# A change to a kernel

A Trainium2 kernel in Tile for eight cores. Each change is traced through the code before it is run; then its result is given, and at the end why.

## The inputs

From the reference program:

~~~python
D_MODEL = 1024
BATCH = 1
SEQ = 1024
DEPTH = 2
CHUNK = 64
Q_BLOCK = 128
HEAD_DIM = 64
NEG_INF = -1e30
LN_EPS = 1e-5
RMS_EPS = 1e-6
MLA_HEADS = 8
MLA_Q_RANK = 384
MLA_KV_RANK = 256
MLA_NOPE = 64
MLA_ROPE = 32
MLA_V = 64
ROPE_THETA = 10000.0
SWA_HEADS = 8
SWA_KV_HEADS = 2
SWA_WINDOW = 128
SWA_LEFT_CHUNKS = SWA_WINDOW // CHUNK
FOX_HEADS = 8
CK_HEADS = 8
CK_LEFT_CHUNKS = 8
REL_MAX = 256
REL_TABLE = REL_MAX + CHUNK
D_FF = -(-8 * D_MODEL // (3 * 256)) * 256
DEEPNORM_ALPHA = (2 * DEPTH) ** 0.25
DEEPNORM_BETA = (8 * DEPTH) ** -0.25
AB_SPLITS = (MLA_Q_RANK, MLA_KV_RANK, MLA_ROPE, SWA_HEADS * HEAD_DIM, SWA_KV_HEADS * HEAD_DIM, SWA_KV_HEADS * HEAD_DIM)
CD_SPLITS = (FOX_HEADS * HEAD_DIM,) * 3 + (FOX_HEADS,) + (CK_HEADS * HEAD_DIM,) * 3
AB_MIX = MLA_HEADS * MLA_V + SWA_HEADS * HEAD_DIM
CD_MIX = (FOX_HEADS + CK_HEADS) * HEAD_DIM
kernel_name = 'hybrid_chunk_causal_mla_swa_fox_relpos_deepnorm'
_drawn_inputs = setup_float32
def setup_float32(seed: int = 0) -> dict:
    key = jax.random.key(0)
    ks = jax.random.split(key, 20)
    ne, no = (DEPTH + 1) // 2, DEPTH // 2
    f32 = jnp.float32
    def normal(k, shape, scale):
        return jax.random.normal(k, shape, f32) * scale
    def gain(k, shape):
        return 1.0 + normal(k, shape, 0.02)
    return {
        'x': normal(ks[0], (BATCH, SEQ, D_MODEL), 1.0),
        'ab_w_in': normal(ks[1], (ne, D_MODEL, sum(AB_SPLITS)), D_MODEL ** -0.5),
        'ab_q_norm': gain(ks[2], (ne, MLA_Q_RANK)),
        'ab_w_uq': normal(ks[3], (ne, MLA_Q_RANK, MLA_HEADS * (MLA_NOPE + MLA_ROPE)), MLA_Q_RANK ** -0.5),
        'ab_kv_norm': gain(ks[4], (ne, MLA_KV_RANK)),
        'ab_w_ukv': normal(ks[5], (ne, MLA_KV_RANK, MLA_HEADS * (MLA_NOPE + MLA_V)), MLA_KV_RANK ** -0.5),
        'ab_sinks': normal(ks[6], (ne, SWA_HEADS), 0.5),
        'ab_w_out': normal(ks[7], (ne, AB_MIX, D_MODEL), DEEPNORM_BETA * AB_MIX ** -0.5),
        'cd_w_in': normal(ks[8], (no, D_MODEL, sum(CD_SPLITS)), D_MODEL ** -0.5),
        'cd_b_forget': jax.random.uniform(ks[9], (no, FOX_HEADS), dtype=f32, minval=1.0, maxval=5.0),
        'cd_rel_bias': normal(ks[10], (no, REL_TABLE, CK_HEADS), 0.2),
        'cd_w_out': normal(ks[11], (no, CD_MIX, D_MODEL), DEEPNORM_BETA * CD_MIX ** -0.5),
        'ln1_g': gain(ks[12], (DEPTH, D_MODEL)),
        'ln1_b': normal(ks[13], (DEPTH, D_MODEL), 0.02),
        'ffn_w_gate': normal(ks[14], (DEPTH, D_MODEL, D_FF), D_MODEL ** -0.5),
        'ffn_w_up': normal(ks[15], (DEPTH, D_MODEL, D_FF), D_MODEL ** -0.5),
        'ffn_w_down': normal(ks[16], (DEPTH, D_FF, D_MODEL), DEEPNORM_BETA * D_FF ** -0.5),
        'ln2_g': gain(ks[17], (DEPTH, D_MODEL)),
        'ln2_b': normal(ks[18], (DEPTH, D_MODEL), 0.02),
    }
def setup_float32(seed=0):
    import zlib
    import numpy as np
    out = dict(_drawn_inputs(seed))
    spreads = {}
    factors = {'ab_q_norm': 8.0, 'ab_kv_norm': 8.0, 'ab_sinks': 74.785, 'cd_rel_bias': 8.0}
    for name, (base, spread) in spreads.items():
        noise = np.random.default_rng([zlib.crc32(name.encode()), seed]).standard_normal(out[name].shape)
        drawn = base * np.exp(spread * noise) if base else spread * noise
        out[name] = jnp.asarray(drawn.astype(out[name].dtype))
    for name, factor in factors.items():
        out[name] = (out[name] * factor).astype(out[name].dtype)
    return out
def setup_inputs():
    return {k: jnp.asarray(v).astype(jnp.bfloat16) for k, v in setup_float32(0).items()}
~~~

## The kernel

This version passes the check below. Parts that the changes do not touch are left out, as marked.

~~~python
import numpy as np
import ml_dtypes
from concourse import bass, mybir
from concourse.masks import make_identity
from concourse.replica_groups import CoreAddress, get_dma_mask_from_physical, logical_to_physical_core_id
BF = mybir.dt.bfloat16
F32 = mybir.dt.float32
FH = mybir.dt.float16
ACT = mybir.ActivationFunctionType
ALU = mybir.AluOpType
AX = mybir.AxisListType
NEG = -1e30
ALPHA = float(4 ** 0.25)
ALL8 = ("core_a", "core_b", "hbm")
GROUPS = [list(range(8))]
def input_shard_spec():
    return {
        "x": (None, ALL8, None),
        "ab_sinks": (None, ALL8),
        "cd_b_forget": (None, ALL8),
        "cd_rel_bias": (None, None, ALL8),
    }
def _bf(a):
    return np.ascontiguousarray(np.asarray(a, np.float32).astype(ml_dtypes.bfloat16))
def _f32(a):
    return np.ascontiguousarray(np.asarray(a, np.float32))
# ... lines 27 to 51 left out
def kernel(tc, ins, outs):
# ... lines 53 to 59 left out
    cscr = nc.dram_tensor("c_scr", [1024], F32)
    fscr = nc.dram_tensor("rel_scr", [768], BF)
    pid = nc.sync.partition_id()
    from contextlib import ExitStack, nullcontext
    es = ExitStack()
    with es:
        cst = es.enter_context(tc.sbuf_pool(name="cst", bufs=1))
# ... lines 67 to 69 left out
        wk = es.enter_context(tc.sbuf_pool(name="wk", bufs=2))
        ps = es.enter_context(tc.psum_pool(name="ps", bufs=2))
        def psA():
            return ps.tile([128, 1024], F32, name="psA", tag="A")
        def psB():
            return ps.tile([128, 512], F32, name="psB", tag="B")
        def psC():
            return ps.tile([128, 512], F32, name="psC", tag="C")
        def psBb():
            return ps.tile([128, 8, 128], BF, name="psBb", tag="B")
        def psBh():
            return ps.tile([128, 8, 128], FH, name="psBh", tag="B")
        def psCh():
            return ps.tile([128, 8, 128], FH, name="psCh", tag="C")
        def warm(n, p=None):
            p = psA()[:, 0:512] if p is None else p
            for _ in range(n):
                tc.keep_in_program_order(nc.tensor.matmul(p, ident[:], wsrc[:], start=True, stop=True))
        def gate(inst, ev):
            tc.add_manual_dep(inst.ins, ev.ins.name, mybir.DependencyInfo(mybir.DependencyClass.Sync, mybir.DependencyReason.DATA), reason="load after send")
        def load(dst, src, ev=None):
            d = nc.sync.dma_start(out=dst, in_=src)
            if ev is not None:
                gate(d, ev)
            return d
        def load_wout(src, ev):
            t = wp.tile([128, 8, 1024], BF, name="wo", tag="wo")
            v = src.rearrange("(two r p) f -> two p r f", two=2, p=64)
            load(t[0:64], v[0], ev)
            return t, lambda e: load(t[64:128], v[1], e)
        def load_gu(layer, ev):
            t = wp.tile([128, 8, 512], BF, name="wgu", tag="wgu")
            for i, nm in enumerate(("ffn_w_gate", "ffn_w_up")):
                load(t[:, :, 256 * i:256 * i + 256], ins[nm][layer].rearrange("(k p) f -> p k f", p=128)[:, :, bass.ds(pid * 256, 256)], ev)
            return t
        def load_gul(layer, evs, t=None, h0=0, sel=(0, 1)):
            if t is None:
                t = wp.tile([128, 8, 1536], BF, name="wgul", tag="wgul")
            for h, ev in enumerate(evs, h0):
                for i in sel:
                    nm = ("ffn_w_gate", "ffn_w_up")[i]
                    c = 768 * h + 384 * i
                    load(t[:, :, c:c + 384], ins[nm][layer].rearrange("(k p) f -> p k f", p=128)[:, :, 2048 + 384 * h:2432 + 384 * h], ev)
            return t
        def load_wd(layer, i, ev):
            w = ins["ffn_w_down"][layer]
            if i == 2:
                t = wp.tile([128, 6, 1024], BF, name="wd2", tag="wd2")
                v = w[2048:2816].rearrange("(r p) d -> p r d", p=128)
            else:
                t = wp.tile([128, 8, 1024], BF, name=f"wd{i}", tag=f"wd{i}")
                v = w[0:2048].rearrange("(r i p) d -> i p r d", i=2, p=128)[i]
            for h in range(4 - i // 2):
                load(t[:, 2 * h:2 * h + 2], v[:, 2 * h:2 * h + 2], ev)
            return t
        x_own = act.tile([128, 1024], BF, name="x_own", tag="xo")
        nc.sync.dma_start(out=x_own[:], in_=ins["x"][0])
        ident = cst.tile([128, 128], BF, name="ident")
        make_identity(nc, ident[:])
        wsrc = cst.tile([128, 512], BF, name="wsrc")
        nc.vector.memset(wsrc[:], 0.5)
        identh = cst.tile([128, 128], FH, name="identh")
        make_identity(nc, identh[:])
        identf = cst.tile([128, 128], F32, name="identf")
        make_identity(nc, identf[:])
        win = ins["ab_w_in"][0].rearrange("(k p) f -> p k f", p=128)
        fa = wp.tile([128, 8192], BF, name="fa", tag="wd1")
        fb = wp.tile([128, 8192], BF, name="fb", tag="wd2")
        fc = wp.tile([128, 8192], BF, name="fc", tag="wd0")
        def part(t, off, kk, nn):
            return t[:, off:off + kk * nn].rearrange("p (k f) -> p k f", k=kk)
# ... lines 141 to 145 left out
        vrow = cst.tile([69, 128], BF, name="vrow")
        load(vrow[64:67, :], ins["ab_q_norm"][0].rearrange("(k p) -> k p", p=128))
        load(vrow[67:69, :], ins["ab_kv_norm"][0].rearrange("(k p) -> k p", p=128))
        for i, nm in enumerate(("ln1_g", "ln1_b", "ln2_g", "ln2_b")):
# ... lines 150 to 152 left out
        ropet = cst.tile([128, 64], F32, name="ropet")
# ... lines 154 to 156 left out
        swab = cst.tile([128, 256], BF, name="swab")
        load(swab[:], swa_d[bass.ds(pid, 1)].rearrange("o p f -> (o p) f"))
        sinkc = cst.tile([128, 1], BF, name="sinkc")
        load(sinkc[:], ins["ab_sinks"][0:1, 0:1].to_broadcast([128, 1]))
        bfc = cst.tile([128, 896], BF, name="bfc")
        mla_mask, fox_mask = bfc[:, 0:128], bfc[:, 128:256]
        ck_mask = bfc[:, 256:896]
        mone = cst.tile([128, 1], F32, name="mone")
        nc.gpsimd.memset(mone[:], -1.0)
        mhalf = cst.tile([128, 2], F32, name="mhalf")
        nc.vector.memset(mhalf[:], -0.5)
        onesb = cst.tile([128, 1], BF, name="onesb")
        nc.vector.memset(onesb[:], 1.0)
        def late_consts(ev):
            bfor = cst.tile([128, 1], BF, name="bfor")
            load(bfor[:], ins["cd_b_forget"][0:1, 0:1].to_broadcast([128, 1]), ev)
            f32c = cst.tile([128, 256], F32, name="f32c")
            load(f32c[:], f32c_d[:, :], ev)
            frow = cst.tile([1, 768], BF, name="frow")
            load(frow[:, 64:384], ins["cd_rel_bias"].rearrange("o t h -> o (t h)"), ev)
            nc.gpsimd.tensor_copy(frow[:, 0:64], frow[:, 64:65].to_broadcast([1, 64]))
            nc.gpsimd.tensor_copy(frow[:, 384:768], frow[:, 383:384].to_broadcast([1, 384]))
            return bfor, f32c[:, 0:128], f32c[:, 128:256], frow
        def chunk_bias(frow):
            load(fscr[:].rearrange("(o f) -> o f", o=1), frow[:])
            hank = cst.tile([128, 640], BF, name="hank")
            base = fscr[:]
            load(hank[:], bass.AP(base.tensor, base.offset, [[1, 128], [1, 640]]))
            ckb = cst.tile([128, 640], F32, name="ckb")
            nc.gpsimd.tensor_tensor(out=ckb[:], in0=ck_mask, in1=hank[:, ::-1], op=ALU.subtract)
            return ckb
        r_qks = rcv.tile([64, 8, 256], BF, name="r_qks")
        r_vs = rcv.tile([128, 8, 64], BF, name="r_vs")
        r_qkm = rcv.tile([96, 8, 256], FH, name="r_qkm")
        r_vm = rcv.tile([128, 8, 64], BF, name="r_vm")
        r_o1 = rcv.tile([128, 8, 128], BF, name="r_o1")
        r_o2 = rcv.tile([128, 8, 128], BF, name="r_o2")
        r_xall = rcv.tile([128, 8192], FH, name="r_xall")
        r_x = [[r_xall[:, 2048 * (2 * h + e):2048 * (2 * h + e + 1)].rearrange("p (r f) -> p r f", r=8) for e in range(2)] for h in range(2)]
        r_out = [r_xall[:, 4096 * h:4096 * h + 4096].bitcast(BF).rearrange("p (r f) -> p r f", r=8) for h in range(2)]
        r_h = [rcv.tile([w, 8, 128], BF, name=f"r_h{i}") for i, w in enumerate((128, 128))]
        shared = [r_qks, r_vs, r_qkm, r_vm, r_o1, r_o2] + r_h + [r_xall]
        cc = es.enter_context(tc.collective(replica_groups=GROUPS, shared_outs=[t[:] for t in shared], sems=27))
        sems = iter(cc.sems)
        def a2a(dst, src):
            sem = next(sems)
            inc = cc.remote_dma_broadcast_einops(dst[:], src, remote_sem=sem, rearrange="R P S F -> S P R F")
            cc.wait_inc(sem, inc, acquire=[dst[:]])
            return cc.last_trigger
        def allg(dst, src):
            sem = next(sems)
            inc = cc.remote_dma_broadcast_einops(dst[:], src, remote_sem=sem, repeat="R p f -> S p R f")
            cc.wait_inc(sem, inc, acquire=[dst[:]])
            return cc.last_trigger
        def lnvec(which, layer, k):
            i = {"ln1_g": 0, "ln1_b": 1, "ln2_g": 2, "ln2_b": 3}[which]
            c = 16 * i + 8 * layer + k
            return vt[:, c:c + 1]
        xT = act.tile([128, 8, 128], BF, name="xT", tag="xTa")
# ... lines 216 to 224 left out
        s_qks = act.tile([64, 8, 256], BF, name="s_qks", tag="t4")
        s_vs = act.tile([128, 8, 64], BF, name="s_vs")
# ... lines 227 to 243 left out
        wo = wp.tile([128, 8, 1024], BF, name="wo", tag="wo")
        wosrc = ins["ab_w_out"][0].rearrange("(two r p) f -> two p r f", two=2, p=64)
        pv = ps.tile([128, 8, 128], BF, name="pvt", tag="C")
        nc.tensor.transpose(pv[:, 0, 0:69], vrow[:, :], ident[0:69, 0:69])
        vt = cst.tile([128, 69], F32, name="vt")
# ... lines 249 to 258 left out
        cqT = act.tile([128, 3, 128], FH, name="cqT")
        ckvT = act.tile([128, 2, 128], FH, name="ckvT")
        sqq = act.tile([128, 5, 128], BF, name="sqq")
        krs = act.tile([128, 32], F32, name="krs")
# ... lines 263 to 272 left out
        var = act.tile([128, 2], F32, name="var")
        nc.vector.tensor_scalar(out=var[:, 0:1], in0=pss[:, 0:1], scalar1=96.0 / 384, scalar2=96e-6, op0=ALU.mult, op1=ALU.add)
        nc.vector.tensor_scalar(out=var[:, 1:2], in0=pss[:, 1:2], scalar1=1.0 / 256, scalar2=1e-6, op0=ALU.mult, op1=ALU.add)
        rs = act.tile([128, 2], F32, name="rs")
        nc.gpsimd.tensor_tensor(out=rs[:], in0=var[:], in1=mhalf[:], op=ALU.pow)
        rsq, rskv = rs[:, 0:1], rs[:, 1:2]
        rsv = act.tile([128, 1], F32, name="rsv")
        nc.vector.tensor_scalar(out=rsv[:], in0=rskv, scalar1=1.0 / ALPHA, scalar2=None, op0=ALU.mult)
        k_sb = act.tile([128, 8, 96], FH, name="k_sb", tag="kq")
        q_sb = act.tile([128, 8, 96], FH, name="q_sb", tag="kqb")
        kt1 = act.tile([128, 32], F32, name="kt1")
        kt2 = act.tile([128, 32], F32, name="kt2")
# ... lines 285 to 296 left out
        s_vm = act.tile([128, 8, 64], BF, name="s_vm")
        qr1 = act.tile([128, 8, 32], F32, name="qr1")
        qr2 = act.tile([128, 8, 32], F32, name="qr2")
# ... lines 300 to 311 left out
        s_qkm = act.tile([96, 8, 256], FH, name="s_qkm", tag="t4b")
# ... lines 313 to 323 left out
        wgu = load_gu(0, g1)
# ... lines 325 to 327 left out
        negsink = cst.tile([128, 1], F32, name="negsink")
        nc.gpsimd.tensor_scalar(out=negsink[:], in0=sinkc[:], scalar1=-1.0, scalar2=None, op0=ALU.mult)
        cdv = wp.tile([128, 8, 385], BF, name="cdv", tag="cd")
        cin = ins["cd_w_in"][0].rearrange("(k p) f -> p k f", p=128)
        Ls = [act.tile([128, 257], F32, name=f"Ls{i}", tag=("hl", "xT_ring")[i], bufs=(1, 2)[i]) for i in range(2)]
        for i in range(2):
            nc.gpsimd.tensor_scalar(out=Ls[i][:, 256:257], in0=sinkc[:], scalar1=-1.0, scalar2=None, op0=ALU.mult)
        def attend(tag, b, j0, lhsT, kT, V, o_dst, negbias=None, diag=None, init=None, sink=None):
            n = (b - j0 + 1) * 128
            nb = n // 128
            S = psA()
# ... lines 339 to 342 left out
            if tag == "s":
                tc.add_manual_dep(mm.ins, mla_last.ins.name, mybir.DependencyInfo(mybir.DependencyClass.NoSync, mybir.DependencyReason.DATA), reason="latent path first")
            if diag is not None:
                nc.tensor.matmul(S[:, n - 128:n], ident[:], diag, start=False, stop=True)
            nm = wk.tile([128, 1], F32, name="nm", tag="nm", bufs=4)
            l = wk.tile([128, 1], F32, name="l", tag="l", bufs=4)
            P = wk.tile([128, 1024], BF, name="P", tag="P", bufs=3)
# ... lines 350 to 352 left out
            else:
                if sink is None:
                    L = wk.tile([128, 1024], F32, name="L", tag="L", bufs=2)
# ... lines 356 to 358 left out
                nc.vector.tensor_tensor_reduce(out=L[:, L0:L0 + n], in0=negbias, in1=S[:, 0:n], scale=1.0, scalar=(init if init is not None else 3e38), op0=ALU.add, op1=ALU.min, accum_out=nm[:])
                nc.scalar.activation(P[:, 0:m], L[:, L0:L0 + m], ACT.Exp, bias=nm[:], scale=-1.0, accum_out=l[:])
            yield
            PTp = psBb()
            for j in range(nb):
                nc.tensor.transpose(PTp[:, j, :], P[:, 128 * j:128 * j + 128], ident[:])
            PT = wk.tile([128, 8, 128], BF, name="PT", tag="PT", bufs=3)
            nc.vector.tensor_copy(PT[:, 0:nb], PTp[:, 0:nb])
            ri = wk.tile([128, 1], F32, name="ri", tag="ri", bufs=4)
            if tag in "cf" and not (tag == "f" and b < 2):
                nc.gpsimd.tensor_tensor(out=ri[:], in0=l[:], in1=mone[:], op=ALU.pow)
            else:
                nc.vector.reciprocal(ri[:], l[:])
            yield
            O = psC()
            for j in range(nb):
                nc.tensor.matmul(O[:, 0:64], PT[:, j, :], V(j0 + j), start=(j == 0), stop=(j == nb - 1))
            nc.scalar.activation(o_dst, O[:, 0:64], ACT.Copy, scale=ri[:])
        def pipeline(gens, manual=True, t0=0):
            gens = list(gens)
            engines = {mybir.EngineType.PE, mybir.EngineType.Activation, mybir.EngineType.DVE}
            with tc.manual_schedule(engines=engines) if manual else nullcontext():
                for t in range(t0, len(gens) + 3):
                    for d in (0, 2, 3):
                        if 0 <= t - d < len(gens):
                            next(gens[t - d], None)
        o_sb = act.tile([128, 8, 128], BF, name="o_sb", tag="osb")
        swa_gens = []
        for b in range(8):
            j0 = max(0, b - 1)
            swa_gens.append(attend("s", b, j0, r_qks[:, b, 0:128], lambda j, m: r_qks[:, j:j + m, 128:256], lambda j: r_vs[:, j, :], o_sb[:, b, 64:128],
                   negbias=swab[:, 128 * (j0 - b + 1):256], init=negsink[:], sink=negsink[:]))
        mla_gens = []
        for b in range(7, -1, -1):
            mla_gens.append(attend("m", b, 0, r_qkm[:, b, 0:128], lambda j, m: r_qkm[:, j:j + m, 128:256], lambda j: r_vm[:, j, :], o_sb[:, b, 0:64], diag=mla_mask))
        pipeline(swa_gens + mla_gens)
        def send_o(o_t, dst, nm):
            so = act.tile([128, 8, 128], BF, name=nm, tag="xo")
            pot = [psBb(), ps.tile([128, 8, 128], BF, name="pot", tag="C")]
            for b in range(8):
                nc.tensor.transpose(pot[b % 2][:, b // 2, :], o_t[:, b, :], ident[:])
            sov = so[:].rearrange("p (b two) t -> p two b t", two=2)
            nc.vector.tensor_copy(sov[:, 0], pot[0][:, 0:4])
            nc.scalar.copy(sov[:, 1], pot[1][:, 0:4])
            warm(5)
            return a2a(dst, so[:])
        go = send_o(o_sb, r_o1, "so1")
        wgul = load_gul(0, (g1, go))
        wd2 = load_wd(0, 2, go)
        pairf = cst.tile([128, 128], F32, name="pairf")
        for h in range(2):
            nc.gpsimd.tensor_tensor(out=pairf[:, 64 * h:64 * h + 64], in0=identf[:, 0:64], in1=identf[:, 64:128], op=ALU.add)
        nc.gpsimd.tensor_scalar(out=pairf[:], in0=pairf[:], scalar1=0.5, scalar2=None, op0=ALU.mult)
        epsr = cst.tile([128, 2], F32, name="epsr")
        nc.gpsimd.memset(epsr[:, 0:1], 0.0)
        nc.gpsimd.memset(epsr[:, 1:2], 1e-5 / ALPHA ** 2)
        class Order:
            def __init__(self):
                self.t, self.steps = 0.0, []
            def flush(self):
                while self.steps and self.steps[0][0] <= self.t:
                    self.steps.pop(0)[1]()
            def unit(self, cost, fn, *a):
                self.flush()
                fn(*a)
                self.t += cost
            def norm(self, steps):
                t = self.t
                self.steps = sorted(self.steps + [(t + d, fn) for d, fn in steps], key=lambda v: v[0])
                return t
            def idle_to(self, t):
                while self.steps and self.steps[0][0] <= t:
                    self.steps.pop(0)[1]()
                self.t = max(self.t, t)
            def done(self):
                while self.steps:
                    self.steps.pop(0)[1]()
        order = Order()
        PE_ONLY = {mybir.EngineType.PE}
        T_PAIR, T_T0, T_T1, T_END = 0.9, 2.4, 2.7, 3.4
        def z_start(z, xc):
            for k in range(4):
                for f in range(2):
                    nc.tensor.matmul(z[64 * f:64 * f + 64, 128 * k:128 * k + 128], xc(f, k), ident[:], start=(k == 0), stop=False)
        def after(inst, prev):
            tc.add_manual_dep(inst.ins, prev.ins.name, mybir.DependencyInfo(mybir.DependencyClass.NoSync, mybir.DependencyReason.DATA), reason="first half first")
        def ln_stats(z, prev=None):
            st = wk.tile([128, 6], F32, name="st", tag="st")
            bs = nc.vector.bn_stats(out=st[:], in_=z)
            if prev is not None:
                after(bs, prev)
            mv = wk.tile([128, 2], F32, name="mv", tag="mv")
            nc.vector.bn_aggr(out=mv[:], in_=st[:])
            pps = []
            def eps():
                pps.append(psB()[:, 0:2])
                nc.tensor.matmul(pps[0], pairf[:], epsr[:], start=True, stop=False)
            def pair():
                pp = pps[0]
                nc.tensor.matmul(pp, pairf[:], mv[:], start=False, stop=True)
                dm = wk.tile([128, 1], F32, name="dm", tag="dm")
                nc.vector.tensor_tensor(out=dm[:], in0=mv[:, 0:1], in1=pp[:, 0:1], op=ALU.subtract)
                ve = wk.tile([128, 1], F32, name="ve", tag="ve")
                nc.vector.scalar_tensor_tensor(out=ve[:], in0=dm[:], scalar=dm[:], in1=pp[:, 1:2], op0=ALU.mult, op1=ALU.add)
                rstd = wk.tile([128, 1], F32, name="rstd", tag="rstd")
                nc.gpsimd.tensor_tensor(out=rstd[:], in0=ve[:], in1=mhalf[:, 0:1], op=ALU.pow)
                negm = wk.tile([128, 1], F32, name="negm", tag="mean")
                nc.vector.tensor_scalar(out=negm[:], in0=pp[:, 0:1], scalar1=-1.0, scalar2=None, op0=ALU.mult)
                return negm, rstd
            return eps, pair
        def ln_T(z, xt, hf, gname, bname, layer, evs, prev=None, last=None):
            eps, pair = ln_stats(z, prev)
            zc = [wk.tile([128, 256], FH, name=f"zc{hf}{e}", tag=f"zc{hf}{e}", bufs=1) for e in range(2)]
            D = wk.tile([128, 64], FH, name=f"D{hf}", tag=f"D{hf}", bufs=1)
            def norm():
                negm, rstd = pair()
                nc.vector.tensor_scalar(out=zc[0][:], in0=z[:, 0:256], scalar1=negm[:], scalar2=None, op0=ALU.add)
                nc.scalar.activation(zc[1][:], z[:, 256:512], ACT.Identity, bias=negm[:])
                nc.vector.tensor_scalar(out=D[:], in0=pairf[:, 0:64], scalar1=rstd[:], scalar2=2.0, op0=ALU.mult, op1=ALU.mult)
            def turn(e):
                p = [psB(), psC()]
                for k in range(2):
                    for f in range(2):
                        nc.tensor.matmul(p[f][:, 64 * k:64 * k + 64], zc[e][64 * f:64 * f + 64, 128 * k:128 * k + 128], D[64 * f:64 * f + 64, :], start=True, stop=True)
                for k in range(2):
                    kk = 2 * e + k
                    ev = nc.vector.tensor_scalar(out=xt[:, hf, 2 * kk, :], in0=p[0][:, 64 * k:64 * k + 64], scalar1=lnvec(gname, layer, kk), scalar2=lnvec(bname, layer, kk), op0=ALU.mult, op1=ALU.add)
                    nc.scalar.activation(xt[:, hf, 2 * kk + 1, :], p[1][:, 64 * k:64 * k + 64], ACT.Identity, bias=lnvec(bname, layer, 4 + kk), scale=lnvec(gname, layer, 4 + kk))
                evs.append(allg(r_x[hf][e], xt[:, hf, 4 * e:4 * e + 4, :].rearrange("p k f -> p (k f)")))
                if last is not None:
                    last.append(ev)
            return order.norm([(T_PAIR - 0.4, eps), (T_PAIR, norm), (T_T0, lambda: turn(0)), (T_T1, lambda: turn(1))])
        def new_xt(nm):
            return act.tile([128, 2, 8, 64], FH, name=nm, tag="xT_ring", bufs=2)
        def xcut(xt, hf):
            return lambda f, k: xt[:, hf, 2 * k + f, :]
        def out_proj_ln(xcs, r_o, w, gname, bname, layer, nm):
            xt = new_xt(nm)
            evs = []
            def mm(zh, hf, r):
                for f in range(2):
                    nc.tensor.matmul(zh[64 * f:64 * f + 64, :], r_o[:, r, 64 * hf:64 * hf + 64], w[:, r, 512 * f:512 * f + 512], start=False, stop=(r == 7))
            for hf in range(2):
                zh = psA()[:, 0:512]
                order.unit(0.27, z_start, zh, xcs(hf))
                for r in range(8):
                    order.unit(0.263, mm, zh, hf, r)
                if hf == 0:
                    last = []
                    tA = ln_T(zh, xt, hf, gname, bname, layer, evs, None, last)
            order.idle_to(tA + T_T1)
            order.idle_to(tA + T_END)
            ln_T(zh, xt, 1, gname, bname, layer, evs, last[-1])
            return xt, evs
        POS = [4 * (q % 2) + q // 2 for q in range(8)]
        def xk(hf, q):
            return r_x[hf][q // 4][:, :, 64 * (q % 4):64 * (q % 4) + 64]
        def xt8(hf, q, t):
            return r_x[hf][q // 4][:, t, 64 * (q % 4):64 * (q % 4) + 64]
        def ffn(xt, wgu, wgul, wdown, tail, mid=None):
            def act_mul(dst, n, g, u):
                th = wk.tile([128, 512], F32, name="th", tag="L", bufs=2)
                nc.scalar.activation(th[:, 0:n], g, ACT.Tanh, scale=0.5)
                gs = wk.tile([128, 512], F32, name="gs", tag="PT", bufs=3)
                nc.vector.scalar_tensor_tensor(out=gs[:, 0:n], in0=th[:, 0:n], scalar=1.0, in1=g, op0=ALU.add, op1=ALU.mult)
                v = lambda t: t.rearrange("p (a b) -> p a b", b=64)
                nc.vector.scalar_tensor_tensor(out=dst, in0=v(gs[:, 0:n]), scalar=0.5 / ALPHA, in1=v(u), op0=ALU.mult, op1=ALU.mult)
            sh = [act.tile([128, 8, 2, 64], BF, name=f"sh{i}", tag=("kq", "kqb")[i]) for i in range(2)]
            hl = act.tile([128, 2, 6, 64], BF, name="hl", tag="hl")
            def loc(p, hf, i, j):
                c = 768 * (j // 3) + 384 * i + 128 * (j % 3)
                for q in range(8):
                    nc.tensor.matmul(p[:, 512 * i + 64 * j:512 * i + 64 * j + 64], wgul[:, POS[q], c:c + 128], xt[:, hf, q, :], start=(q == 0), stop=(q == 7))
            for hf in range(2):
                p = psA()
                for i in range(2):
                    for j in range(6):
                        order.unit(0.264, loc, p, hf, i, j)
                act_mul(hl[:, hf], 384, p[:, 0:384], p[:, 512:896])
            order.done()
            wd = wdown()
            pgu = [[psB(), psC()], [psB(), psC()]]
            for q in range(8):
                for i in range(2):
                    for g in range(2):
                        c = 256 * g + 128 * i
                        nc.tensor.matmul(pgu[i][g][:], wgu[:, POS[q], c:c + 128], xk(0, q), start=(q == 0), stop=(q == 7))
            for i in range(2):
                act_mul(sh[0][:, :, i, :], 512, pgu[i][0][:], pgu[i][1][:])
            ga = a2a(r_h[0], sh[0][:].rearrange("p r i t -> p r (i t)"))
            if mid is not None:
                mid(ga)
            for i in range(2):
                p = psA()
                for g in range(2):
                    c = 256 * g + 128 * i
                    for q in range(8):
                        nc.tensor.matmul(p[:, 512 * g:512 * g + 512], wgu[:, POS[q], c:c + 128], xk(1, q), start=(q == 0), stop=(q == 7))
                act_mul(sh[1][:, :, i, :], 512, p[:, 0:512], p[:, 512:1024])
            if mid is not None:
                tc.keep_in_program_order(nc.scalar.preload_act_table_set("natural_log_exp_and_others"))
            gh = a2a(r_h[1], sh[1][:].rearrange("p r i t -> p r (i t)"))
            def down(zh, h, w, stop):
                for f in range(2):
                    nc.tensor.matmul(zh[64 * f:64 * f + 64, :], h, w[:, 512 * f:512 * f + 512], start=False, stop=stop)
            for hf in range(2):
                zh = psA()[:, 0:512]
                order.unit(0.27, z_start, zh, xcut(xt, hf))
                for j in range(6):
                    order.unit(0.263, down, zh, hl[:, hf, j, :], wd[2][:, j, :], False)
                for i in range(2):
                    for r in range(8):
                        order.unit(0.263, down, zh, r_h[hf][:, r, 64 * i:64 * i + 64], wd[i][:, r, :], i == 1 and r == 7)
                tail(hf, zh)
            return gh
        pe = tc.manual_schedule(engines=PE_ONLY)
        pe.__enter__()
        x1T, evs = out_proj_ln(lambda hf: (lambda f, k: xT[:, 4 * f + k, 64 * hf:64 * hf + 64]), r_o1, wo, "ln1_g", "ln1_b", 0, "x1T")
        def wdown1():
            g2 = evs[-1]
            wd = [load_wd(0, 0, g2), load_wd(0, 1, g2), wd2]
            return wd
        def qkv_load(ga):
            for i, off in enumerate((0, 1544, 512, 2056, 1024, 2568)):
                load(cdv[:, :, 64 * i:64 * i + 64], cin[:, :, bass.ds(pid * 64 + off, 64)], ga)
            load(cdv[:, :, 384:385], cin[:, :, bass.ds(pid + 1536, 1)], ga)
        x2T = new_xt("x2T")
        ev3 = []
        gh = ffn(x1T, wgu, wgul, wdown1, lambda hf, z: ln_T(z, x2T, hf, "ln2_g", "ln2_b", 0, ev3), qkv_load)
        wo, wo_rest = load_wout(ins["cd_w_out"][0], gh)
        order.idle_to(order.t + 0.3)
        pAf = []
        def qk_mm(hf, q):
            for i in range(2):
                nc.tensor.matmul(pAf[hf][i], cdv[:, POS[q], 128 * i:128 * i + 128], xk(hf, q), start=(q == 0), stop=(q == 7))
        p = psA()
        pAf.append((p[:, 0:512], p[:, 512:1024]))
        for q in range(8):
            order.unit(0.526, qk_mm, 0, q)
        order.done()
        g3 = ev3[-1]
        wo_rest(g3)
        wgu = load_gu(1, g3)
        wgul = wp.tile([128, 8, 1536], BF, name="wgul", tag="wgul")
        load_gul(1, (g3,), wgul, 0, (0,))
        pv3 = [psB(), psB(), psC()]
        pAf.append((psA()[:, 0:512], psA()[:, 0:512]))
        pe.__exit__(None, None, None)
        qF = act.tile([128, 1024], BF, name="qF", tag="kq")
        qC = act.tile([128, 1024], BF, name="qC")
        nc.gpsimd.memset(qF[64:128, :], 0.0)
        nc.gpsimd.memset(qC[0:64, :], 0.0)
        kT2 = act.tile([128, 1024], BF, name="kT2", tag="kqb")
        v2 = act.tile([128, 8, 128], BF, name="v2", tag="xTa")
        fz = act.tile([128, 8], F32, name="fz")
        def qk_evac(hf):
            def halfv(t):
                return t.rearrange("p (r h t) -> p h r t", h=2, t=64)[:, hf]
            def ps(t):
                return t.rearrange("p (r t) -> p r t", t=64)
            nc.vector.tensor_scalar(out=halfv(qC[64:128, :]), in0=ps(pAf[hf][0][64:128]), scalar1=-0.125, scalar2=None, op0=ALU.mult)
            nc.scalar.copy(halfv(kT2[:]), ps(pAf[hf][1]))
            nc.scalar.activation(halfv(qF[0:64, :]), ps(pAf[hf][0][0:64]), ACT.Copy, scale=-0.125)
        def v_evac(i):
            m = 3 if i < 2 else 2
            pvv = pv3[i][:, 0:129 * m].rearrange("p (t c) -> p t c", t=m)
            if i < 2:
                nc.vector.tensor_scalar(out=v2[:, 3 * i:3 * i + m, :], in0=pvv[:, :, 0:128], scalar1=1.0 / ALPHA, scalar2=None, op0=ALU.mult)
            else:
                nc.scalar.mul(v2[:, 3 * i:3 * i + m, :], pvv[:, :, 0:128], 1.0 / ALPHA)
        t_abs, t_e, t_l, lf, tot, zero8, inc8, ccol = (act.tile([128, 8], F32, name=nm) for nm in ("t_abs", "t_e", "t_l", "lf", "tot", "zero8", "inc8", "ccol"))
        crt = act.tile([8, 128], F32, name="crt")
        crow = act.tile([128, 1024], F32, name="crow", tag="t4")
        o2_sb = act.tile([128, 8, 128], BF, name="o2_sb", tag="osb")
        nc.gpsimd.memset(zero8[:], 0.0)
        engines = {mybir.EngineType.PE, mybir.EngineType.Activation, mybir.EngineType.DVE}
        gcs = []
        def c_row():
            nc.vector.tensor_copy(crt[:], pct[0:8, 0:128])
            nc.sync.dma_start(out=cscr[:].rearrange("(t p) -> t p", p=128), in_=crt[:])
            gcs.append(nc.sync.dma_start(out=crow[:], in_=cscr[:].rearrange("(o f) -> o f", o=1).to_broadcast([128, 1024])))
        ck_gens, fox_gens = [], []
        for b in range(8):
            j0 = max(0, b - 4)
            ck_gens.append(attend("c", b, j0, qC[:, 128 * b:128 * b + 128], lambda j, m: kT2[:, 128 * j:128 * (j + m)], lambda j: v2[:, j, 64:128], o2_sb[:, b, 64:128],
                   negbias=ckb[:, 128 * (j0 - b + 4):640]))
        for b in range(8):
            n = 128 * (b + 1)
            fox_gens.append(attend("f", b, 0, qF[:, 128 * b:128 * b + 128], lambda j, m: kT2[:, 128 * j:128 * (j + m)], lambda j: v2[:, j, 0:64], o2_sb[:, b, 0:64],
                   negbias=crow[:, 0:n], diag=fox_mask))
        with tc.manual_schedule(engines=engines):
            qk_evac(0)
            for q in range(8):
                for t in range(8):
                    for hf in range(2):
                        nc.tensor.matmul(pv3[t // 3][64 * hf:64 * hf + 64, 129 * (t % 3):129 * (t % 3) + 129], xt8(hf, q, t), cdv[:, POS[q], 256:385], start=(q == 0 and t % 3 == 0), stop=(q == 7 and (t % 3 == 2 or t == 7)))
            for i in range(3):
                m = 3 if i < 2 else 2
                pvv = pv3[i][:, 0:129 * m].rearrange("p (t c) -> p t c", t=m)
                nc.vector.tensor_scalar(out=fz[:, 3 * i:3 * i + m], in0=pvv[:, :, 128], scalar1=bfor[:], scalar2=None, op0=ALU.add)
            nc.vector.scalar_tensor_tensor(out=t_abs[:], in0=fz[:], scalar=-1.0, in1=fz[:], op0=ALU.mult, op1=ALU.max)
            nc.scalar.activation(t_e[:], t_abs[:], ACT.Exp, scale=-1.0)
# ... lines 661 to 665 left out
            pcs = psC()
            nc.tensor.matmul(pcs[:, 0:8], tri, lf[:], start=True, stop=True)
            nc.tensor.matmul(pcs[:, 8:16], onesf, lf[:], start=True, stop=True)
            v_evac(0)
            nc.vector.tensor_copy(tot[:], pcs[:, 8:16])
            nc.vector.tensor_tensor_scan(out=inc8[:], data0=tot[:], data1=zero8[:], initial=0.0, op0=ALU.add, op1=ALU.add)
            nc.vector.tensor_sub(out=inc8[:], in0=inc8[:], in1=tot[:])
            nc.vector.tensor_tensor(out=ccol[:], in0=pcs[:, 0:8], in1=inc8[:], op=ALU.add)
            for q in range(4, 7):
                qk_mm(1, q)
# ... lines 676 to 680 left out
            v_evac(1)
            pipeline(ck_gens + fox_gens[::-1], False)
        gc = gcs[0]
        load_gul(1, (gc,), wgul, 0, (1,))
        load_gul(1, (gc,), wgul, 1)
        wd2 = load_wd(1, 2, gc)
        go2 = send_o(o2_sb, r_o2, "so2")
        wd = [load_wd(1, 0, go2)]
        pe = tc.manual_schedule(engines=PE_ONLY)
        pe.__enter__()
        x3T, ev4 = out_proj_ln(lambda hf: xcut(x2T, hf), r_o2, wo, "ln1_g", "ln1_b", 1, "x3T")
        lng = cst.tile([128, 512], BF, name="lng")
        lnb = cst.tile([128, 512], BF, name="lnb")
        def wdown2():
            g4 = ev4[-1]
            wd.extend([load_wd(1, 1, g4), wd2])
            for t, nm in ((lng, "ln2_g"), (lnb, "ln2_b")):
                for f in range(2):
                    load(t[64 * f:64 * f + 64, :], ins[nm][1:2, 512 * f:512 * f + 512].to_broadcast([64, 512]), g4)
            return wd
        yo = act.tile([128, 2, 512], BF, name="yo", tag="xo")
        ov = out[0].rearrange("(r h t) (f j) -> h f t r j", h=2, t=64, f=2)
        parts = (((1, 4, 0, 512), (4, 8, 0, 512)), ((1, 8, 0, 256), (1, 8, 256, 512)))
        def phys(logical, node):
            return logical_to_physical_core_id(logical, node)
        def send_out(hf):
            fin = [next(sems) for _ in parts[hf]]
            for arm in tc.SwitchCoreId(engines=[mybir.EngineType.Pool], n=128):
                rank, node = arm.logical % 8, arm.node_id_4
                base_core = arm.logical - rank
                if rank == 0:
                    for f, (a, b, c, d) in zip(fin, parts[hf]):
                        total = sum(bin(get_dma_mask_from_physical(phys(base_core + r, node), arm.pa.phys)).count("1") for r in range(a, b))
                        cc.wait_inc(f, total, acquire=[r_out[hf][:, a:b, c:d]])
                else:
                    dst = phys(base_core, node)
                    ca = CoreAddress.from_physical(dst)
                    mask = get_dma_mask_from_physical(arm.pa.phys, dst)
                    for f, (a, b, c, d) in zip(fin, parts[hf]):
                        if a <= rank < b:
                            cc.remote_dma(r_out[hf][:, rank, c:d], yo[:, hf, c:d], remote_sem=f, pid=ca.pnc, routing_id=ca.rid, dma_engine_mask=mask)
            for f in range(2):
                (nc.sync, nc.scalar)[f].dma_start(out=ov[hf, f][:, 0, :], in_=yo[64 * f:64 * f + 64, hf, :])
            for a, b, c, d in parts[hf]:
                for f in range(2):
                    (nc.sync, nc.scalar)[f].dma_start(out=ov[hf, f][:, a:b, c:d], in_=r_out[hf][64 * f:64 * f + 64, a:b, c:d])
        def finish(hf, z):
            if hf == 1:
                order.done()
                pe.__exit__(None, None, None)
                send_out(0)
            eps, pair = ln_stats(z)
            def norm():
                negm, rstd = pair()
                yt = wk.tile([128, 512], F32, name="yt", tag="PT", bufs=3)
                for c in (slice(0, 256), slice(256, 512)):
                    nc.vector.scalar_tensor_tensor(out=yt[:, c], in0=z[:, c], scalar=negm[:], in1=lng[:, c], op0=ALU.add, op1=ALU.mult)
                    nc.vector.scalar_tensor_tensor(out=yo[:, hf, c], in0=yt[:, c], scalar=rstd[:], in1=lnb[:, c], op0=ALU.mult, op1=ALU.add)
            if hf == 0:
                return order.norm([(T_PAIR - 0.4, eps), (T_PAIR, norm)])
            eps()
            norm()
            send_out(1)
        ffn(x3T, wgu, wgul, wdown2, finish)
~~~

## The check

Each version is built for the chip and then run in the instruction-level simulator with its race detector on. The run must end, and the outputs must be finite and agree with the reference within bounds. A version can fail by a data race, a semaphore race, a deadlock, NaN or inf, wrong values, a read of memory that it has not written, or a refusal by the build. The simulator fills memory that was never written with NaN and refuses most reads of bytes that still belong to an earlier tile. Tile gives a tile its slot at its first write; tiles of one tag take their slots in the order in which the code first writes them, while other ready work may be reordered; a deadlock over slots is found when the kernel is built.

## Change 1, to the kernel above

~~~diff
--- before.py
+++ after.py
@@ -409,6 +409,11 @@
         for h in range(2):
             nc.gpsimd.tensor_tensor(out=pairf[:, 64 * h:64 * h + 64], in0=identf[:, 0:64], in1=identf[:, 64:128], op=ALU.add)
         nc.gpsimd.tensor_scalar(out=pairf[:], in0=pairf[:], scalar1=0.5, scalar2=None, op0=ALU.mult)
+        quadf = cst.tile([128, 128], F32, name="quadf")
+        nc.gpsimd.tensor_tensor(out=quadf[:, 0:32], in0=pairf[:, 0:32], in1=pairf[:, 32:64], op=ALU.add)
+        nc.gpsimd.tensor_scalar(out=quadf[:, 0:32], in0=quadf[:, 0:32], scalar1=0.5, scalar2=None, op0=ALU.mult)
+        for h in range(1, 4):
+            nc.gpsimd.tensor_copy(quadf[:, 32 * h:32 * h + 32], quadf[:, 0:32])
         epsr = cst.tile([128, 2], F32, name="epsr")
         nc.gpsimd.memset(epsr[:, 0:1], 0.0)
         nc.gpsimd.memset(epsr[:, 1:2], 1e-5 / ALPHA ** 2)
@@ -466,6 +471,27 @@
                 nc.vector.tensor_scalar(out=negm[:], in0=pp[:, 0:1], scalar1=-1.0, scalar2=None, op0=ALU.mult)
                 return negm, rstd
             return eps, pair
+        def ln_stats4(z):
+            st = wk.tile([128, 6], F32, name="st", tag="st")
+            nc.vector.bn_stats(out=st[:], in_=z)
+            mv = wk.tile([128, 2], F32, name="mv", tag="mv")
+            nc.vector.bn_aggr(out=mv[:], in_=st[:])
+            nc.vector.scalar_tensor_tensor(out=mv[:, 1:2], in0=mv[:, 0:1], scalar=mv[:, 0:1], in1=mv[:, 1:2], op0=ALU.mult, op1=ALU.add)
+            pps = []
+            def eps():
+                pps.append(psB()[:, 0:2])
+                nc.tensor.matmul(pps[0], quadf[:], epsr[:], start=True, stop=False)
+            def pair():
+                pp = pps[0]
+                nc.tensor.matmul(pp, quadf[:], mv[:], start=False, stop=True)
+                negm = wk.tile([128, 1], F32, name="negm", tag="mean")
+                nc.vector.tensor_scalar(out=negm[:], in0=pp[:, 0:1], scalar1=-1.0, scalar2=None, op0=ALU.mult)
+                ve = wk.tile([128, 1], F32, name="ve", tag="ve")
+                nc.vector.scalar_tensor_tensor(out=ve[:], in0=pp[:, 0:1], scalar=negm[:], in1=pp[:, 1:2], op0=ALU.mult, op1=ALU.add)
+                rstd = wk.tile([128, 1], F32, name="rstd", tag="rstd")
+                nc.gpsimd.tensor_tensor(out=rstd[:], in0=ve[:], in1=mhalf[:, 0:1], op=ALU.pow)
+                return negm, rstd
+            return eps, pair
         def ln_T(z, xt, hf, gname, bname, layer, evs, prev=None, last=None):
             eps, pair = ln_stats(z, prev)
             zc = [wk.tile([128, 256], FH, name=f"zc{hf}{e}", tag=f"zc{hf}{e}", bufs=1) for e in range(2)]
@@ -515,7 +541,7 @@
             return r_x[hf][q // 4][:, :, 64 * (q % 4):64 * (q % 4) + 64]
         def xt8(hf, q, t):
             return r_x[hf][q // 4][:, t, 64 * (q % 4):64 * (q % 4) + 64]
-        def ffn(xt, wgu, wgul, wdown, tail, mid=None):
+        def ffn(xt, wgu, wgul, wdown, tail, mid=None, tail4=None):
             def act_mul(dst, n, g, u):
                 th = wk.tile([128, 512], F32, name="th", tag="L", bufs=2)
                 nc.scalar.activation(th[:, 0:n], g, ACT.Tanh, scale=0.5)
@@ -561,7 +587,7 @@
             def down(zh, h, w, stop):
                 for f in range(2):
                     nc.tensor.matmul(zh[64 * f:64 * f + 64, :], h, w[:, 512 * f:512 * f + 512], start=False, stop=stop)
-            for hf in range(2):
+            for hf in range(2 if tail4 is None else 1):
                 zh = psA()[:, 0:512]
                 order.unit(0.27, z_start, zh, xcut(xt, hf))
                 for j in range(6):
@@ -570,6 +596,26 @@
                     for r in range(8):
                         order.unit(0.263, down, zh, r_h[hf][:, r, 64 * i:64 * i + 64], wd[i][:, r, :], i == 1 and r == 7)
                 tail(hf, zh)
+            if tail4 is None:
+                return gh
+            def start4(z, tk):
+                for k in range(2):
+                    for f in range(4):
+                        c = 2 * f + k
+                        nc.tensor.matmul(z[32 * f:32 * f + 32, 128 * k:128 * k + 128], xt[:, 1, 2 * (c % 4) + c // 4, tk], ident[:], start=(k == 0), stop=False, tile_position=(0, 32 * f))
+            def down4(z, h, w, stop):
+                for f in range(4):
+                    nc.tensor.matmul(z[32 * f:32 * f + 32, :], h, w[:, 256 * f:256 * f + 256], start=False, stop=stop, tile_position=(0, 32 * f))
+            for p in range(2):
+                z = psA()[:, 0:256]
+                tk = slice(32 * p, 32 * p + 32)
+                order.unit(0.14, start4, z, tk)
+                for j in range(6):
+                    order.unit(0.132, down4, z, hl[:, 1, j, tk], wd[2][:, j, :], False)
+                for i in range(2):
+                    for r in range(8):
+                        order.unit(0.132, down4, z, r_h[1][:, r, 64 * i + 32 * p:64 * i + 32 * p + 32], wd[i][:, r, :], i == 1 and r == 7)
+                tail4(p, z)
             return gh
         pe = tc.manual_schedule(engines=PE_ONLY)
         pe.__enter__()
@@ -691,54 +737,82 @@
         x3T, ev4 = out_proj_ln(lambda hf: xcut(x2T, hf), r_o2, wo, "ln1_g", "ln1_b", 1, "x3T")
         lng = cst.tile([128, 512], BF, name="lng")
         lnb = cst.tile([128, 512], BF, name="lnb")
+        lng4 = cst.tile([128, 256], BF, name="lng4")
+        lnb4 = cst.tile([128, 256], BF, name="lnb4")
         def wdown2():
             g4 = ev4[-1]
             wd.extend([load_wd(1, 1, g4), wd2])
             for t, nm in ((lng, "ln2_g"), (lnb, "ln2_b")):
                 for f in range(2):
                     load(t[64 * f:64 * f + 64, :], ins[nm][1:2, 512 * f:512 * f + 512].to_broadcast([64, 512]), g4)
+            for t, nm in ((lng4, "ln2_g"), (lnb4, "ln2_b")):
+                for f in range(4):
+                    load(t[32 * f:32 * f + 32, :], ins[nm][1:2, 256 * f:256 * f + 256].to_broadcast([32, 256]), g4)
             return wd
-        yo = act.tile([128, 2, 512], BF, name="yo", tag="xo")
-        ov = out[0].rearrange("(r h t) (f j) -> h f t r j", h=2, t=64, f=2)
-        parts = (((1, 4, 0, 512), (4, 8, 0, 512)), ((1, 8, 0, 256), (1, 8, 256, 512)))
+        yo = act.tile([128, 1024], BF, name="yo", tag="xo")
+        pieces = []
+        for c, n in ((0, 512), (512, 256), (768, 256)):
+            recv = r_xall[:, 8 * c:8 * c + 8 * n].bitcast(BF).rearrange("p (r f) -> p r f", r=8)
+            pieces.append((yo[:, c:c + n], recv, ((1, 4), (4, 8)) if n == 512 else ((1, 8),)))
+        o64 = out[0].rearrange("(r h t) (f j) -> h f t r j", h=2, t=64, f=2)
+        o32 = out[0].rearrange("(r h t) (f j) -> h f t r j", h=4, t=32, f=4)
         def phys(logical, node):
             return logical_to_physical_core_id(logical, node)
-        def send_out(hf):
-            fin = [next(sems) for _ in parts[hf]]
+        def send_out(i):
+            y, recv, groups = pieces[i]
+            fin = [next(sems) for _ in groups]
             for arm in tc.SwitchCoreId(engines=[mybir.EngineType.Pool], n=128):
                 rank, node = arm.logical % 8, arm.node_id_4
                 base_core = arm.logical - rank
                 if rank == 0:
-                    for f, (a, b, c, d) in zip(fin, parts[hf]):
+                    for f, (a, b) in zip(fin, groups):
                         total = sum(bin(get_dma_mask_from_physical(phys(base_core + r, node), arm.pa.phys)).count("1") for r in range(a, b))
-                        cc.wait_inc(f, total, acquire=[r_out[hf][:, a:b, c:d]])
+                        cc.wait_inc(f, total, acquire=[recv[:, a:b, :]])
                 else:
                     dst = phys(base_core, node)
                     ca = CoreAddress.from_physical(dst)
                     mask = get_dma_mask_from_physical(arm.pa.phys, dst)
-                    for f, (a, b, c, d) in zip(fin, parts[hf]):
+                    for f, (a, b) in zip(fin, groups):
                         if a <= rank < b:
-                            cc.remote_dma(r_out[hf][:, rank, c:d], yo[:, hf, c:d], remote_sem=f, pid=ca.pnc, routing_id=ca.rid, dma_engine_mask=mask)
-            for f in range(2):
-                (nc.sync, nc.scalar)[f].dma_start(out=ov[hf, f][:, 0, :], in_=yo[64 * f:64 * f + 64, hf, :])
-            for a, b, c, d in parts[hf]:
+                            cc.remote_dma(recv[:, rank, :], y, remote_sem=f, pid=ca.pnc, routing_id=ca.rid, dma_engine_mask=mask)
+            def store(a, b):
                 for f in range(2):
-                    (nc.sync, nc.scalar)[f].dma_start(out=ov[hf, f][:, a:b, c:d], in_=r_out[hf][64 * f:64 * f + 64, a:b, c:d])
+                    eng = (nc.sync, nc.scalar)[f]
+                    src = y.unsqueeze(1) if a == 0 else recv[:, a:b, :]
+                    if i == 0:
+                        eng.dma_start(out=o64[0, f][:, a:b, :], in_=src[64 * f:64 * f + 64])
+                    else:
+                        for g in (2 * f, 2 * f + 1):
+                            eng.dma_start(out=o32[1 + i, g][:, a:b, :], in_=src[32 * g:32 * g + 32])
+            store(0, 1)
+            for a, b in groups:
+                store(a, b)
         def finish(hf, z):
-            if hf == 1:
-                order.done()
-                pe.__exit__(None, None, None)
-                send_out(0)
             eps, pair = ln_stats(z)
             def norm():
                 negm, rstd = pair()
                 yt = wk.tile([128, 512], F32, name="yt", tag="PT", bufs=3)
-                for c in (slice(0, 256), slice(256, 512)):
-                    nc.vector.scalar_tensor_tensor(out=yt[:, c], in0=z[:, c], scalar=negm[:], in1=lng[:, c], op0=ALU.add, op1=ALU.mult)
-                    nc.vector.scalar_tensor_tensor(out=yo[:, hf, c], in0=yt[:, c], scalar=rstd[:], in1=lnb[:, c], op0=ALU.mult, op1=ALU.add)
-            if hf == 0:
+                nc.vector.scalar_tensor_tensor(out=yt[:], in0=z, scalar=negm[:], in1=lng[:], op0=ALU.add, op1=ALU.mult)
+                nc.vector.scalar_tensor_tensor(out=pieces[0][0], in0=yt[:], scalar=rstd[:], in1=lnb[:], op0=ALU.mult, op1=ALU.add)
+            return order.norm([(T_PAIR - 0.4, eps), (T_PAIR, norm)])
+        regions = [pe]
+        def finish4(p, z):
+            if p == 1:
+                order.done()
+            regions[-1].__exit__(None, None, None)
+            send_out(p)
+            if p == 0:
+                regions.append(tc.manual_schedule(engines=PE_ONLY))
+                regions[-1].__enter__()
+            eps, pair = ln_stats4(z)
+            def norm():
+                negm, rstd = pair()
+                yt = wk.tile([128, 512], F32, name="yt", tag="PT", bufs=3)
+                nc.vector.scalar_tensor_tensor(out=yt[:, 0:256], in0=z, scalar=negm[:], in1=lng4[:], op0=ALU.add, op1=ALU.mult)
+                nc.vector.scalar_tensor_tensor(out=pieces[1 + p][0], in0=yt[:, 0:256], scalar=rstd[:], in1=lnb4[:], op0=ALU.mult, op1=ALU.add)
+            if p == 0:
                 return order.norm([(T_PAIR - 0.4, eps), (T_PAIR, norm)])
             eps()
             norm()
-            send_out(1)
-        ffn(x3T, wgu, wgul, wdown2, finish)
+            send_out(2)
+        ffn(x3T, wgu, wgul, wdown2, finish, None, finish4)
~~~

### Trace

1. The hunks in order.
 - New `quadf` [128,128] F32 in `cst`, built on Pool from `pairf`.
 - New `ln_stats4`: wk tags st, mv, mean, ve, rstd; one `psB()` slot; two matmuls with `quadf`; Vector operations on `mv` and on `pp` in PSUM.
 - `ffn` gains `tail4`: the second half becomes two passes of 32 tokens, with `z = psA()[:, 0:256]`, `start4`, `down4` and `tile_position=(0, 32 * f)`.
 - New `lng4`, `lnb4` [128,256] BF with eight loads.
 - `yo` becomes [128,1024]; `pieces` cuts `yo` and `r_xall` into three; `o64` and `o32` view the output; `send_out(i)` takes its semaphores per group.
 - `finish` and `finish4`: the PE region is closed and reopened, and sends go after p=0, before p=1's norm, and at the end.

2. Are the values of `quadf` right? `pairf` is 0.5 where p%64 == m%64. `pairf[:, 0:32] + pairf[:, 32:64]` is 0.5 where p%32 == m, and 0.5 times that is 0.25. The copies for h=1..3 fill columns 32..127, so all 128 columns are written. The epsr product is 4 × 0.25 × eps = eps. This closes. All operands are SBUF, legal for Pool.

3. Is the PSUM accumulation in `start4` sound? For f=0, k=0 the output is z[0:32, 0:128] with start; k=1 writes 128:256 without start. The Trainium skill on PSUM says that a first_mm clears the bits of the bank in the quadrants written, so k=1 finds clear bits and overwrites. f=3 is z[96:128], its own quadrant, whose bits f=0..2 never touch. `down4` then adds over all 256 columns: j=0..5, then 16 products, with stop on i=1, r=7. The [128,1024] F32 tile takes two banks, and columns 0:256 lie in the first. All four column tiles use row position 0, so the different-row-tile hazard does not arise.

4. Do the indices name the right features? c = 2f+k. `xcut` maps (f,k) to slot 2k+f for feature block 4f+k, so block c lies in slot 2(c%4)+c//4, as written: c=0 gives 0, c=5 gives 3, c=7 gives 7. `ident` puts 128 features at column 128k of quadrant f, feature 256f+128k. The weight slice 256f:256f+256 matches. `hl[:, 1, j, tk]` and `r_h[1][:, r, 64i+32p : 64i+32p+32]` are [128,32], ending at 128 for i=1, p=1. Shapes and bounds hold.

5. Could psA slots deadlock? Tag A has two slots. The tail writes z(hf0), z(p0), z(p1). z(p1) needs z(hf0) released. The hf0 norm is due at t+0.9, and the p=0 units cost 0.14 + 22 × 0.132 = 3.04, so its reads are emitted before z(p1)'s first write. The p=0 norm is likewise emitted within p=1. This closes with `unit` calling `flush`.

6. Is each piece of `yo` written before it is sent? `send_out(0)` follows the p=0 units, so the hf0 norm has written yo[:, 0:512]. `send_out(1)` follows `order.done()`, and `send_out(2)` follows `norm()`. Semaphores: groups give 2+1+1 = 4; before, `parts` gave 2+2 = 4. The 27 still suffice.

7. Can a remote write land in `r_xall` on rank 0 while it still reads `r_x`? Piece 0 covers r_xall[:, 0:4096], the bytes of r_x[0]. A sender's piece 0 needs r_h[0] from rank 0, sent after rank 0's hf0 gate and up products have read r_x[0]. Pieces 1 and 2 (4096:6144, 6144:8192) need r_h[1], sent after the r_x[1] products. Data orders both. Rank 0's Pool waits for the other ranks, which never wait on a later rank 0 event, so no cycle forms.

8. Are the stores right? Row is 128r+64h+t in `o64`, 128r+32h+t in `o32`. For i=1, h=2 is tokens 64..95; for i=2, h=3 is 96..127. Group g stores partitions 32g..32g+31, features 256g onward. Every output row and column is covered once: rank 0 from `y`, ranks 1..7 from `recv`. This closes on values; whether `unsqueeze` exists on that slice is builder behaviour and carries no verdict.

9. `lng4` and `lnb4`: each f loads 32 partitions with columns 256f:256f+256, so all 128 partitions are filled before `norm`. New SBUF is 512+512+512 bytes per partition; the full total cannot be formed from the printed lines.

10. Now `ln_stats4` itself. `mv[:, 1:2]` becomes mean² + var, reading SBUF only. The matmul gives pp0 = mean, pp1 = E[x²] + eps. `negm` reads pp alone. Then:
 `nc.vector.scalar_tensor_tensor(out=ve[:], in0=pp[:, 0:1], scalar=negm[:], in1=pp[:, 1:2], op0=ALU.mult, op1=ALU.add)`.
 Algebraically −mean² + E[x²] + eps is right. But where do the operands lie? `pp` is `psB()[:, 0:2]`, so in0 and in1 are both PSUM tensor inputs of one Vector instruction; `negm` is only the pointer scalar.

11. Is that permitted? The Trainium skill's PSUM page states that a VectorE instruction may take at most one tensor input from PSUM, that with two the second is read as zeros, and that pointer scalars do not count. Neither listed exception covers this instruction. The old `pair` used `in0=dm[:]`, a wk tile, with `in1=pp[:, 1:2]`: one PSUM input. Likewise `act_mul` pairs `th` or `gs` in SBUF with a PSUM operand. The new line breaks the rule in both p=0 and p=1.

12. How would it show? If a check of operands exists, the instruction is refused as it is built, before any run. If the second read gives zeros, ve = −mean², and `ALU.pow` with −0.5 of a negative number gives NaN in rstd and in `yo`. If the simulator reads both operands plainly, the values are right. The skill says that the chip itself reports no error; it does not say what the builder checks.

13. Remaining places: `norm` reads z in PSUM with `lng4` in SBUF, then `yt` and `lnb4` in SBUF, which is legal. wk tags st, mv, mean rotate with their readers emitted beforehand. Sync and scalar DMAs with blocked waits hold back no later ACT compute, since `norm` uses Vector and Pool.

14. Weighing: layout, slots, semaphores and ordering close. The one fault is the `ve` instruction with two PSUM tensor inputs, present on every schedule. Refusal of that operand pair ranks first, since a build check would meet it before any execution; NaN in the last 64 tokens of each core comes second. Passing is left only if nothing enforces the rule. The forecast is that the build refuses the instruction.

Verdict before the run: the build refuses it (chance of passing: 24 in 100).

### Result

The version was refused by the build.

~~~text
ValueError: I-2940: both tensor inputs of this Vector instruction are in PSUM, and the engine takes the second as zeros. Copy one of them to SBUF first
I-2940 was traced at kernel.py:578
~~~

## Trying a fix

Steps 10 and 11 found it: `ve` in `ln_stats4` takes `pp[:, 0:1]` and `pp[:, 1:2]`, both views of one `psB()` slot, the pair that I-2940 names. By the diff's numbering 578 is `p = psA()`, so the operands identify the line. One input must lie in SBUF; the mean is copied there.

~~~diff
--- before.py
+++ after.py
@@ -488,5 +488,7 @@
                 nc.vector.tensor_scalar(out=negm[:], in0=pp[:, 0:1], scalar1=-1.0, scalar2=None, op0=ALU.mult)
                 ve = wk.tile([128, 1], F32, name="ve", tag="ve")
-                nc.vector.scalar_tensor_tensor(out=ve[:], in0=pp[:, 0:1], scalar=negm[:], in1=pp[:, 1:2], op0=ALU.mult, op1=ALU.add)
+                dm = wk.tile([128, 1], F32, name="dm", tag="dm")
+                nc.vector.tensor_copy(dm[:], pp[:, 0:1])
+                nc.vector.scalar_tensor_tensor(out=ve[:], in0=dm[:], scalar=negm[:], in1=pp[:, 1:2], op0=ALU.mult, op1=ALU.add)
                 rstd = wk.tile([128, 1], F32, name="rstd", tag="rstd")
                 nc.gpsimd.tensor_tensor(out=rstd[:], in0=ve[:], in1=mhalf[:, 0:1], op=ALU.pow)
~~~

With `dm` in SBUF, `pp[:, 1:2]` is the only PSUM tensor input, and the value stays E[x²] + eps − mean². With the tag `dm` already in `wk` at this shape, and its earlier readers before this write, no space and no slot deadlock is added. The remaining risk is a fault that the refusal hid: `unsqueeze` on the slice of `yo`, the reopened PE region, the 32-column tiles, or the order of the three remote sends. These closed on paper but have not yet run. Chance of passing: 74 in 100.

The patched version passed the check.

The run confirms that the patch lets the whole change build and pass; it was not run on a chip. It cures the fault: `dm` holds the mean in SBUF, which leaves one PSUM tensor input and the value unchanged. No part of the change is given up; the price is one more Vector copy in each call of `ln_stats4`. The printed lines show no other Vector instruction that needs the same mending. The try's "These closed on paper" is wrong for `unsqueeze`, which step 8 had left open.

## Why change 1 failed

The deciding rule, from the Trainium skill's PSUM page and enforced by the build, is that a Vector instruction takes at most one tensor input from PSUM, pointer scalars not counted. The older `ln_stats` kept to it by first forming `dm` in SBUF with `tensor_tensor`, whose other input `mv[:, 0:1]` is in SBUF, so that `pp[:, 1:2]` was the only PSUM tensor input of its `ve` instruction.

On a chip. The build refuses this version, so no program exists and nothing reaches a chip.

The trace in hindsight. The forecast was right. Steps 10 and 11 decided it, by placing `in0` and `in1` in `pp` and applying the rule of one PSUM input.

Step 7 is false in one point: "Rank 0's Pool waits for the other ranks". `cc.wait_inc` only declares that a semaphore will gain a count: without `block_collective=True` it executes nothing and holds no engine; rank 0's later accesses to `recv[:, a:b, :]` wait. The absence of a cycle still stands.

Step 8 left `unsqueeze` open as builder behaviour; the patched version keeps that line and passes, which settles it. That pass also settles the space total that step 9 could not form and the tag A slots of step 5. The alternatives in step 12, NaN or right values, were not run.

To carry over. When a Vector instruction is rewritten to read matmul results directly, count its tensor inputs in PSUM, leaving out pointer scalars; more than one is refused, and copying one of them to SBUF first brings the count to one.
